# A change to a kernel

A Trainium2 kernel in raw Bass. Each change is traced through the code before it is run; then its result is given, and at the end why.

## The inputs

From the reference program:

~~~python
D_MODEL = 1024
BATCH = 1
SEQ = 1024
DEPTH = 1
GRID_W = 64
CTX_LEN = 256
EPS = 1e-6
ROPE_THETA = 10000.0
Q_BLOCK = 128
BRANCH_WIDTH = D_MODEL // 2
N_BRANCH = 3
DA_HEADS = 4
DA_V_DIM = BRANCH_WIDTH // DA_HEADS
DA_QK_DIM = DA_V_DIM // 2
POOL_WINDOWS = (2, 4, 8, 16)
POOL_GROUPS = 4
POOL_GROUP = BRANCH_WIDTH // POOL_GROUPS
WA_HEAD_DIM = 64
WA_HEADS = BRANCH_WIDTH // WA_HEAD_DIM
WA_KV_HEADS = 2
WA_GROUP = WA_HEADS // WA_KV_HEADS
WA_WINDOW = 128
WA_BLOCK = 128
D_FF = ((8 * D_MODEL + 3 * 256 - 1) // (3 * 256)) * 256
IN_SPLITS = (
    DA_HEADS * 2 * DA_QK_DIM,
    DA_HEADS * 2 * DA_QK_DIM,
    DA_HEADS * DA_V_DIM,
    BRANCH_WIDTH,
    WA_HEADS * WA_HEAD_DIM,
    WA_KV_HEADS * WA_HEAD_DIM,
    WA_KV_HEADS * WA_HEAD_DIM,
    N_BRANCH * D_MODEL,
)
kernel_name = 'hybrid_diffattn_pool_swa_adaln_block'
_drawn_inputs = setup_inputs
def setup_inputs(seed: int = 0) -> dict:
    key = jax.random.key(seed)
    ks = jax.random.split(key, 17)
    def nrm(k, shape, s):
        return jax.random.normal(k, shape, jnp.float32) * s
    return {
        'x': nrm(ks[0], (BATCH, SEQ, D_MODEL), 1.0),
        'c': nrm(ks[1], (BATCH, D_MODEL), 1.0),
        'ctx': nrm(ks[2], (BATCH, CTX_LEN, D_MODEL), 1.0),
        'c_ctx': nrm(ks[3], (D_MODEL,), 1.0),
        'w_ada': nrm(ks[4], (DEPTH, D_MODEL, 6 * D_MODEL), 0.5 * D_MODEL ** -0.5),
        'b_ada': nrm(ks[5], (DEPTH, 6 * D_MODEL), 0.02),
        'norm_g': 1.0 + nrm(ks[6], (DEPTH, 4, D_MODEL), 0.02),
        'w_in': nrm(ks[7], (DEPTH, D_MODEL, IN_WIDTH), D_MODEL ** -0.5),
        'da_lambda': nrm(ks[8], (DEPTH, 4, DA_QK_DIM), 0.1),
        'da_subln_g': 1.0 + nrm(ks[9], (DEPTH, DA_V_DIM), 0.02),
        'pool_w': nrm(ks[10], (DEPTH, POOL_GROUPS, POOL_GROUP, POOL_GROUP), POOL_GROUP ** -0.5),
        'pool_scale': 1.0 + nrm(ks[11], (DEPTH, BRANCH_WIDTH), 0.02),
        'wa_sink': nrm(ks[12], (DEPTH, WA_HEADS), 0.5),
        'w_branch': nrm(ks[13], (DEPTH, N_BRANCH, BRANCH_WIDTH, D_MODEL), BRANCH_WIDTH ** -0.5),
        'w_out': nrm(ks[14], (DEPTH, D_MODEL, D_MODEL), D_MODEL ** -0.5),
        'w_ffn_in': nrm(ks[15], (DEPTH, D_MODEL, 2 * D_FF), D_MODEL ** -0.5),
        'w_ffn_out': nrm(ks[16], (DEPTH, D_FF, D_MODEL), D_FF ** -0.5),
    }
def setup_inputs(seed=0):
    import zlib
    import numpy as np
    out = dict(_drawn_inputs(seed))
    spreads = {}
    factors = {'norm_g': 4.145, 'da_lambda': 5.024, 'da_subln_g': 8.0, 'pool_scale': 8.0, 'wa_sink': 8.0}
    for name, (base, spread) in spreads.items():
        noise = np.random.default_rng([zlib.crc32(name.encode()), seed]).standard_normal(out[name].shape)
        drawn = base * np.exp(spread * noise) if base else spread * noise
        out[name] = jnp.asarray(drawn.astype(out[name].dtype))
    for name, factor in factors.items():
        out[name] = (out[name] * factor).astype(out[name].dtype)
    return out
~~~

## The kernel

This version passes the check below. Parts that the changes do not touch are left out, as marked.

~~~python
import math
from contextlib import ExitStack
import numpy as np
import concourse.bass as bass
from concourse import mybir
F32 = mybir.dt.float32
F32R = mybir.dt.float32r
BF16 = mybir.dt.bfloat16
ALU = mybir.AluOpType
ACT = mybir.ActivationFunctionType
AX = mybir.AxisListType
P = 128
D = 1024
SEQ = 1024
CTX = 256
TOK = SEQ + CTX
KC = D // P
TL = SEQ // P
TT = TOK // P
HALF = 512
NH = SEQ // HALF
GRID_W = 64
# ... lines 23 to 28 left out
WA_KV = 2
WA_GROUP = WA_HEADS // WA_KV
BW = 512
BC = BW // P
# ... lines 33 to 41 left out
def parts_product(pe, out, stat, mov, first, last, onto=False):
# ... lines 43 to 46 left out
class Chain:
    def __init__(self, eng, sem, base=0):
        self.eng, self.sem, self.base, self.n = eng, sem, base, 0
# ... lines 50 to 54 left out
    def link(self, ins):
        self.did(ins)
        self.settle()
# ... lines 58 to 63 left out
        mm = pe.matmul(out, sl, mh, start=False, stop=last)
    return mm
def overlay(nc, skip, name, shape, dtype=F32, side="left"):
    with ExitStack() as held:
        if skip:
            held.enter_context(nc.sbuf_tensor(f"{name}_skip", [P, skip], F32, side=side))
        return held.enter_context(nc.sbuf_tensor(name, shape, dtype, side=side))
def mixer_in(nc, sem, block, banks, io, keep):
# ... lines 72 to 75 left out
    PRODUCTS = 7
    UN = [(c, k) for c in range(3) for k in range(KC)]
    CH = [range(0, 4), range(4, 8), range(8, 10)]
    PAIRS = "ggrgrururgrgr" + "g" * 7
    NP = len(PAIRS)
    order = {kind: [p for p in range(NP) if PAIRS[p] == kind] for kind in "gru"}
    before = lambda kinds, p: sum(PAIRS[i] in kinds for i in range(p))
    assert [len(order[k]) for k in "gru"] == [12, 6, 2]
    with ExitStack() as ctx:
        sb = lambda n, s, d=F32: ctx.enter_context(nc.sbuf_tensor(n, s, d))
# ... lines 86 to 109 left out
        w_hi = [ring[:, i, 0, :, :] for i in range(PRODUCTS)]
        w_lo = [ring[:, i, 1, :, :] for i in range(PRODUCTS)]
# ... lines 112 to 136 left out
        rows = spare[0:2, 512:1024].rearrange("p (a n) -> p a n", a=2)
# ... lines 138 to 140 left out
        small_in, x_in = sem("in_small"), {c: sem(f"in_x{c}") for c in (1, 2)}
# ... lines 142 to 157 left out
        s_ready, w_hi_ready, w_lo_ready, acc_done = sem("pr_s"), sem("pr_w_hi"), sem("pr_w_lo"), sem("pr_acc")
# ... lines 159 to 186 left out
        def _(sp):
# ... lines 188 to 255 left out
            for p in range(NP):
# ... lines 257 to 281 left out
                if PAIRS[p] != "r":
                    dst = io["gates"].rearrange("i m p n -> (i m) p n") if PAIRS[p] == "g" else io["u"]
                    first = 2 * before(PAIRS[p], p)
# ... lines 285 to 394 left out
        def _(act):
# ... lines 396 to 557 left out
            def late_products(p):
# ... lines 559 to 561 left out
                for j in (2, 3):
                    act.wait_ge(late_in[j], 32 + 17 * n + 16)
                    for k in range(KC):
                        ins = act.activation(late_w[j][:, k, :], late_w[j][:, k, :], ACT.Copy, scale=keep["silu_x"][:, k:k + 1])
# ... lines 566 to 651 left out
        def _(v):
# ... lines 653 to 694 left out
            for i in range(2):
                ins = v.tensor_tensor_reduce(out=lamp[:, i, :], in0=lamv[:, 2 * i, :], in1=lamv[:, 2 * i + 1, :],
# ... lines 697 to 834 left out
            def late_sums(p, j, between=lambda: None):
# ... lines 836 to 850 left out
                for k in range(KC):
                    if k == 2:
                        between()
                    for a, out in enumerate(outs):
                        if k == 0:
                            v.wait_ge(late_in[j + a], 32 + 16 * (n // 4 + 1))
                            ins = v.tensor_scalar(out, late_w[j + a][:, 0, :], silu_x[:, 0:1], None, ALU.mult)
                        else:
                            v.wait_ge(dve, ch.n - (a == 0 or k < KC - 1))
                            ins = v.scalar_tensor_tensor(out=out, in0=late_w[j + a][:, k, :], scalar=silu_x[:, k:k + 1], in1=out,
# ... lines 861 to 902 left out
def load_head(io, sp, h, buffers, landed):
    q, k, ks, val = buffers
# ... lines 905 to 910 left out
def window_buffers(keep):
    q, k, ks, val = keep["head0"]
# ... lines 913 to 923 left out
def diff(nc, sem, block, banks, io, keep):
    psum, ident, neg_lam, o, ss = keep["psum"], keep["ident"], keep["neg_lam"], keep["o"], keep["o_ss"]
# ... lines 926 to 928 left out
    with ExitStack() as ctx:
        sb = lambda n, s, d=F32: ctx.enter_context(nc.sbuf_tensor(n, s, d))
# ... lines 931 to 1012 left out
        def _(pool):
# ... lines 1014 to 1017 left out
            for g, w in enumerate(POOL_WINDOWS):
# ... lines 1019 to 1024 left out
                other = win[i]
# ... lines 1026 to 1037 left out
                    nc.clear_and_free_semaphores(keep["past"])
# ... lines 1039 to 1043 left out
        def _(pe):
# ... lines 1045 to 1071 left out
            def products(t, bank):
# ... lines 1073 to 1194 left out
def window(nc, sem, block, banks, io, keep):
    psum, ident, y_hi, y_lo = keep["psum"], keep["ident"], keep["y_hi"], keep["y_lo"]
    o_da, ss, sub_g = keep["o"], keep["o_ss"], keep["sub_g"]
    KU = 2 * TL
    UN = WA_KV * KU
    BAND = 3 * P
    KEYS = CTX + BAND
    GROUPS = 2 * BC
# ... lines 1203 to 1205 left out
    with ExitStack() as ctx:
        sb = lambda n, s, d=F32: ctx.enter_context(nc.sbuf_tensor(n, s, d))
        q_st, k_st, k_sw = window_buffers(keep)
        on = [sb(f"on{j}", [P, 4, P]) for j in range(2)]
# ... lines 1210 to 1227 left out
        passed = sem("wa_passed")
        first = keep["merge_first"]
# ... lines 1230 to 1233 left out
        pw_ready, pooled_ready, late_ready, late_out = sem("wa_pw"), sem("wa_pooled"), sem("wa_late"), sem("wa_late_out")
# ... lines 1235 to 1315 left out
        def _(pe):
# ... lines 1317 to 1357 left out
            def products(u):
# ... lines 1359 to 1393 left out
            def cond_sums(part):
# ... lines 1395 to 1398 left out
                for n in range(KC):
                    mm = pe.matmul(bank[:, n:n + 1], keep["stage"][part][:, n * P:(n + 1) * P], one[:], start=True, stop=True)
                mm.then_inc(turned[b], 1)
            pe.wait_ge(*att["cleared"])
            pe.sem_inc(passed, 1)
            for i in range(STEPS):
                if i < UN:
                    scores(i)
                if i == UN + 1:
                    for s in range(2):
                        pe.wait_ge(exp_done[s], UN + 1)
                    pe.wait_ge(*final("da", GROUPS - 1))
# ... lines 1411 to 1417 stand in the diff
                    turn(i - 1)
                if 0 <= i - 3 < UN:
                    out(i - 3)
# ... lines 1421 to 1425 left out
                        row_sum(n)
                if i in DA_STEPS:
# ... lines 1428 to 1433 stand in the diff
        @block.scalar
        def _(act):
            def exp(u, s):
# ... lines 1437 to 1442 left out
                act.activation(e[u % 2][s][:, 0:keys], psum[:, 2 * s * HALF + CTX:2 * s * HALF + CTX + keys], ACT.Exp, scale=SCALE,
# ... lines 1444 to 1454 left out
            def output_hi(u):
# ... lines 1456 to 1458 left out
                act.activation(y_hi[2][:, kv * 2 + pair, blk * P:(blk + 1) * P], banks[4 + b][:, 0:P], ACT.Copy).then_inc(yc_hi_ready, 1)
            def row_copy(n):
# ... lines 1461 to 1465 left out
                act.activation(out[:, n % NH * HALF:(n % NH + 1) * HALF], banks[4 + b], ACT.Copy).then_inc(sums_read, 1)
                act.wait_ge(sums_read, n + 1)
                act.sem_inc(free[b], 1)
            def da_hi(g):
# ... lines 1470 to 1472 left out
                act.activation(y_part(y_hi, 0, g), banks[4 + b], ACT.Copy, scale=sub_g[:, 0:1]).then_inc(ya_hi_ready, 1)
            def pool_hi(g):
                b, used = slot("pool", g)
                act.wait_ge(turned[b], used + 1)
                act.activation(y_part(y_hi, 1, g), banks[4 + b], ACT.Copy, scale=pscale[:, g // NH:g // NH + 1]).then_inc(pooled_ready, 1)
            act.wait_ge(*att["cleared"])
            act.sem_inc(passed, 1)
            for done in att["exps"]:
                act.wait_ge(*done[0])
            for s in range(2):
                act.sem_inc(exp_done[s], 1)
            act.wait_ge(*att["last_out"])
            for b in range(4):
                act.sem_inc(free[b], 1)
            for i in range(STEPS):
# ... lines 1488 to 1493 stand in the diff
                    sinks(i)
                if 0 <= i - 3 < UN:
# ... lines 1496 to 1501 left out
                        row_copy(n)
                if i in DA_STEPS:
# ... lines 1504 to 1512 stand in the diff
            pool.memset(ones, 1.0).then_inc(ones_ready, 1)
            pool.wait_ge(rows_in, 64)
            ch = Chain(pool, pool_step)
            for i, out in enumerate((gate_row[:], late_row)):
                pool.wait_ge(sums_read, 2 * i + 2)
                ch.link(pool.tensor_tensor(out, out, row_in_sb[2 * i], ALU.add))
                ch.link(pool.tensor_tensor(out, out, row_in_sb[2 * i + 1], ALU.mult))
            pool.sem_inc(late_ready, 1)
# ... lines 1521 to 1533 left out
        def _(v):
# ... lines 1535 to 1553 left out
            def output(u):
# ... lines 1555 to 1561 left out
                v.sem_inc(free[b], 1)
            def copy_out(u, part):
# ... lines 1564 to 1567 left out
                for n0, s, k0, cnt in split_runs(squares(u)[part]):
                    ins = v.tensor_copy(pt[u % 2][:, s, k0:k0 + cnt, :],
                                        banks[4 + b][:, n0 * P:(n0 + cnt) * P].rearrange("p (k n) -> p k n", n=P))
                ins.then_inc(free[b], 1)
# ... lines 1572 to 1582 left out
            def pool_lo(g):
                b, used = slot("pool", g)
                v.wait_ge(pooled_ready, g + 1)
# ... lines 1586 to 1588 left out
            v.wait_ge(*att["cleared"])
            v.sem_inc(passed, 1)
            v.memset(one[:], 1.0).then_inc(one_ready, 1)
            for i in range(STEPS):
                if i - 1 in COND_STEPS:
# ... lines 1594 to 1597 left out
                    ins = v.tensor_tensor(m2[:, n * KC:(n + 1) * KC], banks[4 + b][:, 0:KC], bias_t[:, (3 + n) * KC:(4 + n) * KC], ALU.add)
                    ins.then_inc(free[b], 1)
# ... lines 1600 to 1623 left out
                if i in POOL_STEPS:
                    pool_lo(POOL_STEPS.index(i))
                if i < UN:
                    reciprocals(ch, i)
def split_runs(todo):
    runs = []
    for n, (s, k) in enumerate(todo):
# ... lines 1631 to 1633 left out
            runs.append([n, s, k, 1])
    return runs
def merge_first(nc, sem, banks, keep):
# ... lines 1637 to 1649 stand in the diff
        act.activation(w0_hi[:, i], keep["b_raw"][0][:, i], ACT.Copy).then_inc(first["hi"], 1)
    def lo(pool, i):
        pool.wait_ge(first["hi"], i + 1)
        pool.tensor_tensor(w0_lo[:, i], keep["b_raw"][0][:, i], w0_hi[:, i].bitcast(F32), ALU.subtract).then_inc(first["lo"], 1)
    first["product"], first["act"], first["pool"] = product, hi, lo
    keep["merge_first"] = first
def merge(nc, sem, block, banks, io, keep):
    y_hi, y_lo, m = keep["y_hi"], keep["y_lo"], keep["m"]
    psum, first, done = keep["psum"], keep["merge_first"], keep["branches"]
# ... lines 1659 to 1672 stand in the diff
                sp.dma_start(keep["stage"][j][:], io["w_out"][j * P:(j + 1) * P, :]).then_inc(keep["o_in"][j], 16)
            sp.wait_ge(*done["rows"])
            for j in range(2):
                sp.dma_start(g[j][:], gates[j]).then_inc(g_in[j], 16)
            for t in range(2, KC):
                j = t % 2
                if t == 2:
                    sp.wait_ge(first["lo"], 3)
                else:
                    sp.wait_ge(w_lo_ready, t - 2)
                sp.dma_start(w_raw[j][:], io["w_br"][t]).then_inc(w_in[j], 16)
                sp.wait_ge(m_ready, t - 1)
                sp.dma_start(g[j][:], gates[t]).then_inc(g_in[j], 16)
        @block.tensor
        def _(pe):
# ... lines 1688 to 1695 stand in the diff
                            pe.wait_ge(*done["ring"][b])
                    else:
                        pe.wait_ge(taken, n - 3)
                    for k in range(BC):
                        mm = wide_product(pe, [banks[2 * r + h] for h in range(NH)],
                                          (w_hi[t % 2][:, i, k, :], w_lo[t % 2][:, i, k, :]),
                                          [(y_hi[i][:, k, h * HALF:(h + 1) * HALF], y_lo[i][:, k, h * HALF:(h + 1) * HALF])
                                           for h in range(NH)], k == 0, k == BC - 1)
                    mm.then_inc(acc_done, 1)
        @block.scalar
        def _(act):
            act.wait_ge(*done["rows"])
            for t in range(1, KC):
                act.wait_ge(w_in[t % 2], 16 * (t // 2 + 1))
                if t >= 3:
                    act.wait_ge(acc_done, 3 * (t - 1))
                act.activation(w_hi[t % 2][:], w_raw[t % 2][:], ACT.Copy).then_inc(w_hi_ready, 1)
# ... lines 1713 to 1718 stand in the diff
        def _(v):
            ch = Chain(v, dve)
# ... lines 1721 to 1759 stand in the diff
        x_ready, xn_ready, turned, full_ready, h_ready, sums_done, dve = (
            sem(f"rs_{n}") for n in ("x", "xn", "turned", "full", "h", "sums", "dve"))
        chunk_done, part_hi, part_lo, t2_sum, t4_sum = (sem(f"rs_{n}") for n in ("chunk", "part_hi", "part_lo", "t2_sum", "t4_sum"))
# ... lines 1763 to 1768 left out
        raw = [[stage[j][:].rearrange("p (k c) -> p k c", c=P) for j in range(2)], [own_raw[:, j, :, :] for j in range(2)]]
        i_in = keep["i_in"]
        f_hi = [m_hi[0][:, 0:KH], own_hi[:, 0], own_hi[:, 1], m_hi[0][:, KH:KC], m_hi[1][:, 0:KH], m_hi[1][:, KH:KC], own_hi[:, 2]]
        f_lo = [m_lo[0][:, 0:KH], own_lo[:, 0], own_lo[:, 1], m_lo[0][:, KH:KC], m_lo[1][:, 0:KH], m_lo[1][:, KH:KC], own_lo[:, 2]]
# ... lines 1773 to 1780 left out
        fw_hi_ready, fw_lo_ready, s_ready, prod_done, t1_ready, p5_ready, z_ready, u2_ready, fx_ready, silu_ready, f_ready, fdve = (
            sem(f"fi_{n}") for n in ("w_hi", "w_lo", "s", "acc", "t1", "p5", "z", "u2", "x", "silu", "f", "dve"))
# ... lines 1783 to 1807 left out
        def pairs(eng, step, own=1):
            for p in range(1, own):
                step(p, p)
            with eng.Fori((own - 1) // 2, FC // 2 - 1) as it:
                for j in range(2):
                    step(it * 2 + (1 + j), 1 + j)
# ... lines 1814 to 1831 stand in the diff
            sp.wait_ge(chunk_done, 6)
            for j in range(2):
                sp.dma_start(raw[1][j], w_ff[1, j]).then_inc(i_in[1], 16)
# ... lines 1835 to 1838 left out
            def step(p, q):
                if q:
                    sp.wait_ge(fw_lo_ready, p * PRODUCTS + PRODUCTS)
                else:
                    sp.wait_ge(m_lo_ready, TL + 1)
# ... lines 1844 to 1853 left out
            for p in (FC - 2, FC - 1):
                if p == FC - 2:
                    sp.wait_ge(fw_lo_ready, (FC - 1) * PRODUCTS)
                    for j in range(2):
                        sp.dma_start(stage[j][:], io["w_ffn_out"][j * P:(j + 1) * P, :]).then_inc(keep["u_in"][j], 16)
# ... lines 1859 to 1865 left out
        def _(pe):
            BANK = (0, 2, 3, 0, 1, 2, 3)
            ONTO = (3, 5, 6)
            def turn(t):
# ... lines 1870 to 1875 stand in the diff
            def product(i, q, ready=lambda k: None):
                mh, ml = MOVING[i]
                for k in range(KH):
                    ready(k)
# ... lines 1880 to 1892 stand in the diff
                                           k == 0, k == KC - 1)
                    if t == LAST and k < KC - 1:
                        mm.then_inc(chunk_done, 1)
                mm.then_inc(acc_done, 1)
                if t:
                    turn(t - 1)
            pe.wait_ge(m_lo_ready, TL + 1)
            pe.wait_ge(taken, TL - 1)
            pe.wait_ge(h_ready, FH)
            product(0, 0).then_inc(prod0, 1)
            pe.wait_ge(t1_ready, 1)
            product(3, 0).then_inc(prod0, 1)
# ... lines 1905 to 1910 left out
            pe.wait_ge(taken, TL)
            product(1, 0).then_inc(prod0, 1)
            pe.wait_ge(w0_lo, w0_at(2))
            pe.wait_ge(part_lo, 2 * FH)
            product(2, 0).then_inc(prod0, 1)
            pe.wait_ge(w0_lo, w0_at(4))
            pe.wait_ge(t_lo_ready[T2], 1)
            product(4, 0, lambda k: pe.wait_ge(t2b_lo_ready, k // 2 + 1)).then_inc(prod0, 1)
            pe.wait_ge(w0_lo, w0_at(6))
            pe.wait_ge(z_ready, 1)
            product(6, 0, lambda k: pe.wait_ge(t_lo_ready[T4], k + 1)).then_inc(prod0, 1)
            pe.wait_ge(w0_lo, w0_at(5))
            product(5, 0, lambda k: pe.wait_ge(t_lo_ready[B22], k + 1)).then_inc(prod0, 1)
            pe.wait_ge(prod0, PRODUCTS)
            pe.sem_inc(prod_done, PRODUCTS + 1)
            pe.wait_ge(full_ready, KC * TL)
            def step(p, q):
                for i in range(1 if q == 1 else 0, PRODUCTS):
# ... lines 1929 to 1935 left out
                    product(i, q).then_inc(prod_done, 1)
# ... lines 1937 to 1943 left out
        def _(act):
            def cut_m(t):
                if t >= 2:
                    act.wait_ge(acc_done, t - 1)
                act.activation(m_hi[t % 2][:], m[:, :, t * P:(t + 1) * P], ACT.Copy).then_inc(m_hi_ready, 1)
            def square(t):
                act.wait_ge(acc_done, t + 1)
# ... lines 1951 to 1967 left out
            def cut_ff():
                act.wait_ge(acc_done, LAST)
                act.wait_ge(i_in[0], 32)
                act.activation(m_hi[0][:], raw[0][0], ACT.Copy).then_inc(m_hi_ready, 1)
            def t1_hi(t):
                if t == FH:
                    act.wait_ge(m_lo_ready, TL)
                act.wait_ge(sums_done, 2 * (t - FH) + 1)
                act.activation(t1_part[0][:, :, first_half(t)], h2[:, 0:KH, first_half(t)], ACT.Copy).then_inc(part_hi, 1)
            def t3_hi(t):
                act.wait_ge(sums_done, 2 * (t - FH) + 2)
                act.activation(t3_part[0][:, :, first_half(t)], h2[:, 0:KH, second_half(t)], ACT.Copy).then_inc(part_hi, 1)
            def first_weight_hi(i):
                if sums(i):
                    act.wait_ge(s_ready, sums(i))
                act.activation(f_hi[i], source(0, i), ACT.Copy).then_inc(w0_hi, 1)
            def weight_hi(p, q, i):
# ... lines 1985 to 1991 left out
                else:
                    act.wait_ge(prod_done, n - PRODUCTS + 1)
# ... lines 1994 to 2002 stand in the diff
                if t + 2 < TL:
                    cut_m(t + 2)
# ... lines 2005 to 2021 left out
            act.sem_inc(fw_hi_ready, PRODUCTS)
# ... lines 2023 to 2028 left out
            def first_product(p, q):
                act.wait_ge(prod_done, p * PRODUCTS + 1)
                act.wait_ge(u2_ready, p)
                act.activation(t1, banks[4 * (q % 2)], ACT.Copy).then_inc(t1_ready, 1)
            def second_product(p, q):
# ... lines 2034 to 2040 left out
                act.activation(z[:], banks[4 * (q % 2) + 2], ACT.Copy).then_inc(p5_ready, 1)
# ... lines 2042 to 2051 left out
            def step(p, q):
                first_product(p, q)
                if q == FC - 1:
                    second_product(p, q)
                    act.wait_ge(*keep["ffn"]["three"])
# ... lines 2057 to 2093 left out
        def _(pool):
            def cut_m(t):
                pool.wait_ge(m_hi_ready, t + 1)
                nc.gpsimd.tensor_tensor(m_lo[t % 2][:], m[:, :, t * P:(t + 1) * P], m_hi[t % 2][:].bitcast(F32),
                                        ALU.subtract).then_inc(m_lo_ready, 1)
            def half_sums(t):
# ... lines 2100 to 2104 left out
                if t == LAST - 1:
                    pool.sem_inc(fw_lo_ready, PRODUCTS)
# ... lines 2107 to 2116 left out
            def t_part_lo(n, ks, at, hi, done):
                pool.wait_ge(t_hi_ready[n], hi)
                pool.tensor_tensor(t_lo[:, n, ks, at], src[n][:, ks, at], t_hi[:, n, ks, at].bitcast(F32), ALU.subtract)\
                    .then_inc(done, 1)
            def step(p, q):
                if q == FC - 1:
                    early["pool"](pool, 0)
                    early["pool"](pool, 1)
# ... lines 2125 to 2130 stand in the diff
            half_sums(FH)
            pool.wait_ge(m_hi_ready, TL + 1)
            nc.gpsimd.tensor_tensor(m_lo[0][:], raw[0][0], m_hi[0][:].bitcast(F32), ALU.subtract).then_inc(m_lo_ready, 1)
# ... lines 2134 to 2150 left out
        def _(v):
# ... lines 2152 to 2179 left out
            def s2(p, q):
# ... lines 2181 to 2183 left out
                else:
                    v.wait_ge(m_lo_ready, TL + 1)
                v.wait_ge(s_ready, p * 4 + 2)
                v.tensor_tensor(gate[:, 0:KH], up[:, 0:KH], gate[:, 0:KH], ALU.subtract).then_inc(s_ready, 1)
            def s4(p, q):
                gate, up = raw[q % 2]
                if q:
# ... lines 2191 to 2202 stand in the diff
                v.wait_ge(ss_ready, 2 * t + 1)
                v.tensor_scalar(ss[:, t % 2, 0:1], ss[:, t % 2, 0:1], 1.0 / D, EPS, ALU.mult, ALU.add).then_inc(mean_ready, 1)
                v.wait_ge(root_ready, 2 * t + 1)
                ch.link(v.reciprocal(root(0), root(0)))
                if t:
                    v.wait_ge(turned, t)
                ch.link(v.scalar_tensor_tensor(out=xn[:], in0=acc, scalar=root(0), in1=row[:], op0=ALU.mult, op1=ALU.mult))
                v.sem_inc(taken, 1)
                v.wait_ge(x_in[t % 2], 16 * (t // 2 + 1))
                v.tensor_tensor(x[t % 2][:], x[t % 2][:], xn[:], ALU.add).then_inc(x_ready, 1)
# ... lines 2213 to 2216 left out
                v.tensor_scalar(ss[:, t % 2, 1:2], ss[:, t % 2, 1:2], 1.0 / D, EPS, ALU.mult, ALU.add).then_inc(mean_ready, 1)
# ... lines 2218 to 2220 left out
                v.tensor_scalar(xn[:], x[t % 2][:], root(1), None, ALU.mult).then_inc(xn_ready, 1)
# ... lines 2222 to 2256 left out
            def t_part_lo(n, ks, at, hi, done):
                v.wait_ge(t_hi_ready[n], hi)
                v.tensor_tensor(t_lo[:, n, ks, at], src[n][:, ks, at], t_hi[:, n, ks, at].bitcast(F32), ALU.subtract).then_inc(done, 1)
# ... lines 2260 to 2314 left out
            v.sem_inc(f_ready, 4)
# ... lines 2316 to 2324 left out
def ffn_out_buffers(nc, sem, io, keep):
    with ExitStack() as ctx:
        sb = lambda n, s, d=F32: ctx.enter_context(nc.sbuf_tensor(n, s, d))
        T, BUFS = 4, 4
        b = {"y": [sb(f"u_y{t}", [P, D]) for t in range(T)], "x": [sb(f"u_x{t}", [P, D]) for t in range(T)],
             "row": sb("late_row", [P, D]), "junk": sb("u_junk", [P, D], BF16), "ss": sb("u_ss", [P, 2 * T])}
        late = [[sb(f"u_{n}{j}", [P, w], F32R) for j in (2, 3)] for n, w in (("hi", D), ("lo", D), ("fhi", HALF), ("flo", HALF))]
    T_HI = KC * HALF
    first = [[overlay(nc, T_HI + D * (2 * j + n), f"u_{part}{j}", [P, D], F32R, "right") for j in range(2)]
# ... lines 2334 to 2339 left out
    w_raw, w_in = keep["stage"], keep["u_in"]
# ... lines 2341 to 2343 left out
        act.activation(b["w_hi"][k][:], w_raw[k][:], ACT.Copy).then_inc(b["w_hi_sem"], 1)
# ... lines 2345 to 2352 left out
        v.tensor_tensor(b["w_lo"][k][:], w_raw[k][:], b["w_hi"][k][:].bitcast(F32), ALU.subtract).then_inc(b["w_lo_sem"], 1)
# ... lines 2354 to 2360 left out
def ffn_out(nc, sem, block, banks, io, keep):
    psum, f_raw, f_in, w_raw, w_in = keep["psum"], keep["f_raw"], keep["f_in"], keep["stage"], keep["u_in"]
    T = 4
# ... lines 2364 to 2366 left out
    with ExitStack() as ctx:
        b = keep["ffn_out"]
        w_hi, w_lo, f_hi, f_lo, y, x, row, junk, ss = (b[n] for n in ("w_hi", "w_lo", "f_hi", "f_lo", "y", "x", "row", "junk", "ss"))
        before = keep["ffn"]
        x_in, row_in = [sem(f"fo_x_in{t}") for t in range(T)], sem("fo_row_in")
        w_hi_ready, w_lo_ready, f_hi_ready, f_lo_ready, acc_k = (b[n + "_sem"] for n in ("w_hi", "w_lo", "f_hi", "f_lo", "acc_k"))
        acc_done = sem("fo_acc")
# ... lines 2374 to 2393 left out
        def _(sp):
# ... lines 2395 to 2411 left out
            w_out = io["w_ffn_out"].rearrange("(k p) n -> k p n", p=P)
# ... lines 2413 to 2505 left out
        def _(v):
            def cut(c, k, q):
                s, j = place(c, k, q)
                v.wait_ge(w_hi_ready, s + 1)
                v.tensor_tensor(w_lo[j][:], w_raw[(q + c * FC) % 2][:], w_hi[j][:].bitcast(F32), ALU.subtract)\
                 .then_inc(w_lo_ready, 1)
            ch = Chain(v, dve)
            def scale(c):
                v.wait_ge(row_in, 16)
                for t in range(T):
# ... lines 2516 to 2518 left out
                    v.tensor_scalar(one, one, 1.0 / D, EPS, ALU.mult, ALU.add).then_inc(mean_ready, 1)
# ... lines 2520 to 2529 left out
def tables():
    f = np.float32
    rows = SEQ // GRID_W
# ... lines 2533 to 2576 left out
def program(nc, io, upto=99):
    with ExitStack() as ctx:
        lasting = lambda name: ctx.enter_context(nc.semaphore(name))
        taken = []
        def sem(name):
            taken.append(nc.alloc_semaphore(name=name))
            return taken[-1]
        tensor = lambda stack, n, s, d=F32, side="left": stack.enter_context(nc.sbuf_tensor(n, s, d, side=side))
        psum = ctx.enter_context(nc.psum_tensor("psum", [P, 8 * HALF], F32))
        banks = [psum[:, i * HALF:(i + 1) * HALF] for i in range(8)]
        keep = {"psum": psum, "silu_x": tensor(ctx, "silu_x", [P, KC]), "ident": tensor(ctx, "ident", [P, P]),
                "neg_lam": tensor(ctx, "neg_lam", [P, 1]), "sub_g": tensor(ctx, "sub_g_sb", [P, 1]),
                "gate_row": tensor(ctx, "gate_row", [P, D]),
                "A2": tensor(ctx, "A2", [P, KC]), "B2": tensor(ctx, "B2", [P, KC])}
# ... lines 2591 to 2604 left out
        both = ctx.enter_context(ExitStack())
        block = both.enter_context(nc.Block())
# ... lines 2607 to 2610 left out
        live = [keep["products"][0], keep["last_gate"][0]] + [out[0] for out in keep["gates_out"]] + \
               [keep["last_reads"][n] for n in ("c11", "u2", "c12", "c21", "c22")]
        keep["past"] = [s for s in taken if all(s is not other for other in live)]
        taken[:] = [s for s in taken if all(s is not other for other in keep["past"])]
        keep["stage"] = [tensor(ctx, f"stage{j}", [P, D]) for j in range(2)]
        keep["late_rows"] = tensor(attention, "late_rows", [P, 2 * D], F32, "right")
        keep["o"] = tensor(attention, "o", [P, DA_HEADS * TL, P], F32, "right")
        keep["o_ss"] = tensor(attention, "o_squares", [P, DA_HEADS * TL], F32, "right")
        keep["wa_const"] = {n: tensor(attention, f"wa_{n}", [P, w], d, "right") for n, w, d in
                            (("ident_r", P, F32R), ("mask_r", 3 * P, F32R), ("sink", WA_HEADS, F32), ("nsink", WA_HEADS, F32),
                             ("pscale", BC, F32))}
        rest = keep["gate_row"][:, HALF:]
        keep["cond_small"] = [rest[:, 0:6 * KC], rest[:, 6 * KC:10 * KC].rearrange("p (a k) -> p a k", k=KC),
# ... lines 2624 to 2629 stand in the diff
        if upto < 5:
            both.close()
            return
        keep["b_in"] = [lasting(f"b_in{j}") for j in range(2)]
        if True:
            keep["b_raw"] = [tensor(ys, f"b_raw{j}", [P, 3, BC, P]) for j in range(2)]
            for j, part in enumerate(("hi", "lo")):
                if j == 0:
                    keep["rows"] = overlay(nc, 0, "rows", [P, 4, D])
                    keep["early"] = overlay(nc, 4 * D, "early", [P, 2 * D])
                y0 = tensor(ys, f"y_{part}0", [P, BC, SEQ], F32R)
# ... lines 2641 to 2655 stand in the diff
            with ExitStack() as h2:
                keep["h2"] = tensor(h2, "h2", [P, KC, SEQ])
                keep["b1_hi"] = tensor(h2, "b1_hi", [P, KC, HALF], F32R)
                keep["b1_lo"] = tensor(h2, "b1_lo", [P, KC, HALF], F32R)
                for n in ("cut_hi", "cut_lo"):
                    keep[n] = [tensor(h2, f"{n}{j}", [P, KC, P], F32R) for j in range(2)]
# ... lines 2662 to 2672 stand in the diff
    laid = lay_out(**inputs)
    laid.update(tables())
    nc = bacc.Bacc("TRN2", target_bir_lowering=False, num_devices=1)
    io = {k: nc.dram_tensor(f"in_{k}", a.shape, mybir.dt.from_np(a.dtype), kind="ExternalInput").ap()
          for k, a in laid.items()}
    for k, shape in SCRATCH.items():
        io[k] = nc.dram_tensor(f"{k}_dram", shape, F32, kind="Internal").ap()
    io["out"] = nc.dram_tensor("out", [SEQ, D], F32, kind="ExternalOutput").ap()
    program(nc, io)
    result = run_bass_kernel_spmd(nc, [{f"in_{k}": a for k, a in laid.items()}], core_ids=[0])
    return result.results[0]["out"].reshape(1, SEQ, D)
~~~

## The check

Each version is built for the chip and then run in the instruction-level simulator with its race detector on. The run must end, and the outputs must be finite and agree with the reference within bounds. A version can fail by a data race, a semaphore race, a deadlock, NaN or inf, wrong values, a read of memory that it has not written, or a refusal by the build. The simulator fills memory that was never written with NaN and refuses most reads of bytes that still belong to an earlier tile.

## Change 1, to the kernel above

~~~diff
--- before.py
+++ after.py
@@ -1411,7 +1411,7 @@
                     first["product"](pe, 0)
                 if i == UN + 2:
                     pe.wait_ge(*final("pool", GROUPS - 1))
-                    first["product"](pe, 1)
+                    first["product"](pe, 1, range(2))
                 if 0 <= i - 2 < UN:
                     products(i - 2)
                 if 0 <= i - 1 < UN:
@@ -1428,6 +1428,7 @@
                     turn_da(DA_STEPS.index(i))
                 if i in POOL_STEPS:
                     pool_product(POOL_STEPS.index(i))
+            first["product"](pe, 1, range(2, BC))
             for b in range(2):
                 pe.wait_ge(*last_use(b))
             pe.wait_ge(*final("out", UN - 1))
@@ -1488,6 +1489,10 @@
                 if i < UN:
                     exp(i, 0)
                     exp(i, 1)
+                if UN - 2 <= i <= UN:
+                    if i == UN - 2:
+                        act.wait_ge(pooled_ready, GROUPS)
+                    first["act"](act, i - UN + 2)
                 if 0 <= i - 1 < UN:
                     copy_out(i - 1)
                 if i < UN:
@@ -1504,9 +1509,6 @@
                     da_hi(DA_STEPS.index(i))
                 if i in POOL_STEPS:
                     pool_hi(POOL_STEPS.index(i))
-                if i == UN:
-                    for n in range(3):
-                        first["act"](act, n)
         @block.gpsimd
         def _(pool):
             pool.wait_ge(*att["products"])
@@ -1637,13 +1639,14 @@
     w0_hi, w0_lo = keep["w0_parts"]
     y_hi, y_lo = keep["y_hi"], keep["y_lo"]
     first = {"hi": sem("mg_w0_hi"), "lo": sem("mg_w0_lo"), "acc": sem("mg_acc")}
-    def product(pe, i):
+    def product(pe, i, ks=range(BC)):
         pe.wait_ge(first["lo"], i + 1)
-        for k in range(BC):
+        for k in ks:
             mm = wide_product(pe, [banks[2 * i + n] for n in range(NH)], (w0_hi[:, i, k, :], w0_lo[:, i, k, :]),
                               [(y_hi[i][:, k, n * HALF:(n + 1) * HALF], y_lo[i][:, k, n * HALF:(n + 1) * HALF])
                                for n in range(NH)], k == 0, k == BC - 1)
-        mm.then_inc(first["acc"], 1)
+        if k == BC - 1:
+            mm.then_inc(first["acc"], 1)
     def hi(act, i):
         if i == 0:
             act.wait_ge(keep["b_in"][0], 16)
@@ -1659,14 +1662,17 @@
     with ExitStack() as ctx:
         sb = lambda n, s, d=F32: ctx.enter_context(nc.sbuf_tensor(n, s, d))
         w_raw, w_in = keep["b_raw"], keep["b_in"]
-        w_hi = [sb(f"b_hi{j}", [P, 3, BC, P], F32R) for j in range(2)]
-        w_lo = [sb(f"b_lo{j}", [P, 3, BC, P], F32R) for j in range(2)]
+        w_hi, w_lo = zip(*[[sb(f"b_{n}{j}", [P, 3, BC, P], F32R) for n in ("hi", "lo")] for j in range(2)])
         g = [sb(f"b_g{j}", [P, 3, SEQ]) for j in range(2)]
         tmp = sb("b_tmp", [P, SEQ])
         g_in = [sem(f"mg_g_in{j}") for j in range(2)]
         w_hi_ready, w_lo_ready, m_ready, taken, dve = (sem(f"mg_{n}") for n in ("w_hi", "w_lo", "m", "taken", "dve"))
         acc_done = first["acc"]
         gates = io["gates"].rearrange("i m p n -> m p i n")
+        order = lambda t: (2, 0, 1) if t == KC - 1 else (0, 1, 2)
+        keep["merge"] = {"rows": (m_ready, KC), "early_rows": (m_ready, KC - 1), "products": (acc_done, 3 * KC),
+                         "branch2": (acc_done, 3 * KC - 2), "branch0": (acc_done, 3 * KC - 1), "tile6": (acc_done, 3 * KC - 3),
+                         "banks": [(taken, 3 * KC - 3 + r) for r in range(4)], "cleared": (w_lo_ready, KC - 1)}
         @block.sync
         def _(sp):
             for j in range(2):
@@ -1688,8 +1694,8 @@
             first["product"](pe, 2)
             for t in range(1, KC):
                 pe.wait_ge(w_lo_ready, t)
-                for i in range(3):
-                    n = 3 * t + i
+                for a, i in enumerate(order(t)):
+                    n = 3 * t + a
                     r = n % 4
                     if n == 3:
                         for b in (2, 3):
@@ -1713,6 +1719,9 @@
         @block.gpsimd
         def _(pool):
             for t in range(1, KC):
+                if t == 4:
+                    pool.wait_ge(m_ready, 2)
+                    nc.clear_and_free_semaphores(keep["past_branches"])
                 pool.wait_ge(w_hi_ready, t)
                 pool.tensor_tensor(w_lo[t % 2][:], w_raw[t % 2][:], w_hi[t % 2][:].bitcast(F32), ALU.subtract).then_inc(w_lo_ready, 1)
         @block.vector
@@ -1721,39 +1730,41 @@
             for t in range(KC):
                 out = m[:, t, :]
                 v.wait_ge(g_in[t % 2], 16 * (t // 2 + 1))
-                for i in range(3):
-                    n = 3 * t + i
+                for a, i in enumerate(order(t)):
+                    n = 3 * t + a
                     r = n % 4
                     v.wait_ge(acc_done, n + 1)
-                    ins = v.tensor_tensor(out if i == 0 else tmp[:], psum[:, 2 * r * HALF:2 * (r + 1) * HALF],
+                    ins = v.tensor_tensor(out if a == 0 else tmp[:], psum[:, 2 * r * HALF:2 * (r + 1) * HALF],
                                           g[t % 2][:, i, :], ALU.mult)
                     ins.then_inc(taken, 1)
                     v.wait_ge(taken, n + 1)
-                    if i == 1:
+                    if a == 1:
                         ch.link(v.tensor_tensor(out, out, tmp[:], ALU.add))
-                    if i == 2:
+                    if a == 2:
                         v.tensor_tensor(out, out, tmp[:], ALU.add).then_inc(m_ready, 1)
                         v.wait_ge(m_ready, t + 1)
 def residual_ffn_in(nc, sem, block, banks, io, keep):
     psum, ident, m, h2, b1_hi, b1_lo = (keep[n] for n in ("psum", "ident", "m", "h2", "b1_hi", "b1_lo"))
     A2, B2, row = keep["A2"], keep["B2"], keep["gate_row"]
-    RAW = 4
     FH = TL // 2
     PRODUCTS = 7
     LAST = TL - 1
     stage = keep["stage"]
     with ExitStack() as ctx:
         sb = lambda n, s, d=F32: ctx.enter_context(nc.sbuf_tensor(n, s, d))
-        w_in = keep["o_in"] + [sem(f"rs_w_in{j}") for j in (2, 3)]
+        w_in = keep["o_in"] + [sem(f"rs_w_in{j}") for j in range(2, 6)]
+        before, passed, m_first = keep["merge"], sem("rs_passed"), sem("rs_m_first")
+        FIRST = (0, 1, 5, 6, 2, 3, 4, 7)
+        PLACE = {0: 0, 1: 1, 5: 2, 6: 3, 2: 4, 3: 5, 4: 0, 7: 1}
+        chunk_at = lambda k: FIRST.index(k) + 1
         with ExitStack() as first:
             fb = lambda n, s, d=F32: first.enter_context(nc.sbuf_tensor(n, s, d))
             w_hi, w_lo = fb("o_hi", [P, KC, D], F32R), fb("o_lo", [P, KC, D], F32R)
             x = [fb(f"o_x{j}", [P, D]) for j in range(2)]
             junk, xn = fb("o_junk", [P, D], BF16), fb("o_xn", [P, D])
-            full = fb("o_full", [P, KC, P])
             ss, rs = fb("o_ss", [P, 2, 2]), fb("o_rs", [P, 2, 2])
         m_hi, m_lo = keep["cut_hi"], keep["cut_lo"]
-        w_raw = [w[:] for w in stage] + [xn[:], full[:].rearrange("p k q -> p (k q)")]
+        w_raw = [w[:] for w in stage] + [keep["o_raw"][:, j, :] for j in range(4)]
         x_in, x_out = ([sem(f"rs_{n}{j}") for j in range(2)] for n in ("x_in", "x_out"))
         w_hi_ready, w_lo_ready, m_hi_ready, m_lo_ready = (sem(f"rs_{n}") for n in ("w_hi", "w_lo", "m_hi", "m_lo"))
         acc_done, ss_ready, mean_ready, root_ready, taken = (sem(f"rs_{n}") for n in ("acc", "ss", "mean", "root", "taken"))
@@ -1814,18 +1825,24 @@
             step(FC - 1, FC - 1)
         @block.sync
         def _(sp):
-            for k in range(2, KC):
-                if k >= RAW:
-                    sp.wait_ge(w_lo_ready, k - RAW + 1)
-                sp.dma_start(w_raw[k % RAW], io["w_out"][k * P:(k + 1) * P, :]).then_inc(w_in[k % RAW], 16)
+            sp.wait_ge(*before["cleared"])
+            sp.sem_inc(passed, 1)
+            sp.wait_ge(*before["branch0"])
+            for k in FIRST[2:]:
+                if PLACE[k] < 2:
+                    sp.wait_ge(w_lo_ready, PLACE[k] + 1)
+                sp.dma_start(w_raw[PLACE[k]], io["w_out"][k * P:(k + 1) * P, :]).then_inc(w_in[PLACE[k]], 16)
+            sp.wait_ge(*before["rows"])
+            for t in range(2):
+                sp.dma_start(x[t][:], io["x"][t * P:(t + 1) * P, :]).then_inc(x_in[t], 16)
             for j in range(2):
-                sp.wait_ge(w_lo_ready, KC - RAW + 1 + j)
+                sp.wait_ge(w_lo_ready, KC - 1 + j)
                 sp.dma_start(raw[0][j], w_ff[0, j]).then_inc(i_in[0], 16)
             for t in range(TL):
                 if t >= 2:
                     sp.wait_ge(x_out[t % 2], 16 * (t // 2))
                     sp.wait_ge(xn_ready, t - 1)
-                sp.dma_start(x[t % 2][:], io["x"][t * P:(t + 1) * P, :]).then_inc(x_in[t % 2], 16)
+                    sp.dma_start(x[t % 2][:], io["x"][t * P:(t + 1) * P, :]).then_inc(x_in[t % 2], 16)
                 if t:
                     sp.wait_ge(x_ready, t)
                     sp.dma_start(io["x_mid"][t - 1], x[(t - 1) % 2][:]).then_inc(x_out[(t - 1) % 2], 16)
@@ -1870,6 +1887,8 @@
                 pe.wait_ge(xn_ready, t + 1)
                 if t >= 2:
                     pe.wait_ge(full_ready, KC * (t - 1))
+                else:
+                    pe.wait_ge(*before["banks"][2 + t])
                 for k in range(KC):
                     mm = pe.transpose(turned_x(t, k), xn[:, k * P:(k + 1) * P], ident[:])
                 mm.then_inc(turned, 1)
@@ -1880,13 +1899,22 @@
                     mm = parts_product(pe, banks[4 * (q % 2) + BANK[i]], (f_hi[i][:, k, :], f_lo[i][:, k, :]),
                                        (mh[:, k, :], ml[:, k, :]), k == 0 and i not in ONTO, k == KH - 1, i in ONTO)
                 return mm
+            pe.wait_ge(*before["cleared"])
+            pe.sem_inc(passed, 1)
             for t in range(TL):
-                pe.wait_ge(m_lo_ready, t + 1)
-                if t >= 2:
+                if t == 0:
+                    pe.wait_ge(m_first, 2)
+                else:
+                    pe.wait_ge(m_lo_ready, t + 1)
+                if t < 2:
+                    pe.wait_ge(*before["banks"][t])
+                else:
                     pe.wait_ge(taken, t - 1)
-                for k in range(KC):
+                for k in FIRST if t == 0 else range(KC):
                     if t == 0:
-                        pe.wait_ge(w_lo_ready, k + 1)
+                        pe.wait_ge(w_lo_ready, chunk_at(k))
+                        if k == KC - 1:
+                            pe.wait_ge(m_lo_ready, 1)
                     for n in range(NH):
                         mm = parts_product(pe, banks[2 * (t % 2) + n], (m_hi[t % 2][:, k, :], m_lo[t % 2][:, k, :]),
                                            (w_hi[:, k, n * HALF:(n + 1) * HALF], w_lo[:, k, n * HALF:(n + 1) * HALF]),
@@ -1994,9 +2022,19 @@
                 act.activation(f_hi[i], source(q, i), ACT.Copy).then_inc(fw_hi_ready, 1)
             def t_part_hi(n, ks, at):
                 act.activation(t_hi[:, n, ks, at], src[n][:, ks, at], ACT.Copy).then_inc(t_hi_ready[n], 1)
-            for k in range(KC):
-                act.wait_ge(w_in[k % RAW], 16 * (k // RAW + 1))
-                act.activation(w_hi[:, k, :], w_raw[k % RAW], ACT.Copy).then_inc(w_hi_ready, 1)
+            act.wait_ge(*before["cleared"])
+            act.sem_inc(passed, 1)
+            act.wait_ge(*before["branch2"])
+            for k in FIRST:
+                if k == FIRST[2]:
+                    act.wait_ge(*before["branch0"])
+                    act.wait_ge(*before["early_rows"])
+                    act.activation(m_hi[0][:, 0:KC - 1, :], m[:, 0:KC - 1, 0:P], ACT.Copy).then_inc(m_first, 1)
+                if k == KC - 1:
+                    act.wait_ge(*before["products"])
+                act.wait_ge(w_in[PLACE[k]], 16 if k in FIRST[:6] else 32)
+                act.activation(w_hi[:, k, :], w_raw[PLACE[k]], ACT.Copy).then_inc(w_hi_ready, 1)
+            act.wait_ge(*before["rows"])
             cut_m(1)
             for t in range(LAST):
                 square(t)
@@ -2125,6 +2163,20 @@
                     return
                 for i in range(PRODUCTS):
                     weight_lo(p + 1, q + 1, i)
+            def weight_low(k):
+                pool.wait_ge(w_hi_ready, chunk_at(k))
+                pool.wait_ge(w_lo_ready, chunk_at(k) - 1)
+                pool.tensor_tensor(w_lo[:, k, :], w_raw[PLACE[k]], w_hi[:, k, :].bitcast(F32), ALU.subtract).then_inc(w_lo_ready, 1)
+            pool.sem_inc(passed, 1)
+            pool.wait_ge(*before["tile6"])
+            weight_low(0)
+            weight_low(1)
+            pool.wait_ge(m_first, 1)
+            pool.tensor_tensor(m_lo[0][:, 0:KC - 1, :], m[:, 0:KC - 1, 0:P], m_hi[0][:, 0:KC - 1, :].bitcast(F32),
+                               ALU.subtract).then_inc(m_first, 1)
+            pool.wait_ge(*before["early_rows"])
+            weight_low(5)
+            weight_low(6)
             pool.wait_ge(m_lo_ready, 1)
             for t in range(1, TL):
                 cut_m(t)
@@ -2191,12 +2243,16 @@
                     v.wait_ge(fw_lo_ready, p * PRODUCTS + 4)
                 v.wait_ge(s_ready, p * 4 + 3)
                 v.tensor_tensor(gate[:, KH:KC], gate[:, KH:KC], gate[:, 0:KH], ALU.subtract).then_inc(s_ready, 1)
-            v.tensor_copy(m_hi[0][:], m[:, :, 0:P]).then_inc(m_hi_ready, 1)
+            v.wait_ge(*before["cleared"])
+            v.sem_inc(passed, 1)
+            v.tensor_copy(m_hi[0][:, KC - 1, :], m[:, KC - 1, 0:P]).then_inc(m_hi_ready, 1)
             v.wait_ge(m_hi_ready, 1)
-            v.tensor_tensor(m_lo[0][:], m[:, :, 0:P], m_hi[0][:].bitcast(F32), ALU.subtract).then_inc(m_lo_ready, 1)
-            for k in range(KC):
-                v.wait_ge(w_hi_ready, k + 1)
-                v.tensor_tensor(w_lo[:, k, :], w_raw[k % RAW], w_hi[:, k, :].bitcast(F32), ALU.subtract).then_inc(w_lo_ready, 1)
+            v.tensor_tensor(m_lo[0][:, KC - 1, :], m[:, KC - 1, 0:P], m_hi[0][:, KC - 1, :].bitcast(F32), ALU.subtract)\
+             .then_inc(m_lo_ready, 1)
+            for k in FIRST[4:]:
+                v.wait_ge(w_hi_ready, chunk_at(k))
+                v.wait_ge(w_lo_ready, chunk_at(k) - 1)
+                v.tensor_tensor(w_lo[:, k, :], w_raw[PLACE[k]], w_hi[:, k, :].bitcast(F32), ALU.subtract).then_inc(w_lo_ready, 1)
             for t in range(TL):
                 acc = psum[:, 2 * (t % 2) * HALF:2 * (t % 2 + 1) * HALF]
                 root = lambda i: rs[:, t % 2, i:i + 1]
@@ -2624,6 +2680,7 @@
                               rest[:, 10 * KC:12 * KC]]
         keep["cond_in"] = sem("da_cond_in")
         keep["wa_const_in"], keep["wa_const_ready"] = sem("wa_const_in"), sem("wa_const")
+        keep["o_raw"] = overlay(nc, 2 * BC * SEQ + 2 * 3 * BC * P, "o_raw", [P, 4, D])
         ys = ctx.enter_context(ExitStack())
         keep["y1"] = [tensor(ys, f"y_{part}1", [P, BC, SEQ], F32R) for part in ("hi", "lo")]
         diff(nc, sem, block, banks, io, keep)
@@ -2641,15 +2698,15 @@
                 keep[f"y_{part}"] = [y0, keep["y1"][j]]
             for part in ("hi", "lo"):
                 keep[f"y_{part}"].append(tensor(ys, f"y_{part}2", [P, BC, SEQ], F32R))
+            past = list(taken)
             merge_first(nc, sem, banks, keep)
+            merge_sems = [s for s in taken if all(s is not other for other in past)]
             window(nc, sem, block, banks, io, keep)
+            keep["past_branches"] = [s for s in taken if all(s is not other for other in merge_sems)]
             keep["o_in"] = [lasting(f"o_in{j}") for j in range(2)]
             attention.close()
             merge(nc, sem, block, banks, io, keep)
             ys.close()
-            both.close()
-            nc.clear_and_free_semaphores(taken)
-            nc.all_engine_barrier()
             for n in ("i_in", "u_in"):
                 keep[n] = [sem(f"{n}{j}") for j in range(2)]
             ffn_out_buffers(nc, sem, io, keep)
@@ -2662,11 +2719,9 @@
                 keep["m_parts"] = overlay(nc, 0, "m_parts", [P, 2, 2, KH, HALF], F32R, "right")
                 keep["f_raw"] = [overlay(nc, KC * SEQ + j * HALF, f"u_f{j}", [P, HALF], F32, "right") for j in range(2)]
                 keep["f_in"] = [sem(f"fo_f_in{j}") for j in range(2)]
-                ffn = ctx.enter_context(ExitStack())
-                ffn_block = ffn.enter_context(nc.Block())
-                residual_ffn_in(nc, sem, ffn_block, banks, io, keep)
-        ffn_out(nc, sem, ffn_block, banks, io, keep)
-        ffn.close()
+                residual_ffn_in(nc, sem, block, banks, io, keep)
+        ffn_out(nc, sem, block, banks, io, keep)
+        both.close()
 def kernel(**inputs):
     import concourse.bacc as bacc
     from concourse.bass_utils import run_bass_kernel_spmd
~~~

### Trace

1. The hunks in order:
 - Window PE: branch product 1 is split into k=0,1 at UN+2 and k=2,3 after the loop (banks 2,3).
 - Window ScalarE: `first["act"]` moves from the end of step UN to steps UN-2..UN, behind `pooled_ready`.
 - `merge_first`: `product` takes `ks` and increments only at k==3.
 - Merge: buffer order hi0,lo0,hi1,lo1; tile 7 order (2,0,1); the `keep["merge"]` thresholds; Pool clears `past_branches` at t==4.
 - Residual: `full` dropped, six raw slots, `FIRST`/`PLACE`, new semaphores `passed`, `m_first`; new waits on SP, PE, ScalarE, Pool, VectorE.
 - Program: `o_raw` overlay; block close, clear and barrier removed; one block to the end.

2. Split product. Banks 2 and 3 get start at k=0 and stop at k=3. `first["acc"]` rises once, since k ends at 1 in the first call. Other window work printed uses `banks[4 + b]`, and scores end at step UN-1, before UN+2. The accumulation survives the gap.

3. Moved `first["act"]`. UN=2*16=32, so the calls come at i=30,31,32 with n=0,1,2. At i=30 ScalarE waits `pooled_ready` >= 8, which its own `pool_hi` raises. If POOL_STEPS reached 30 this would hang; the definition of POOL_STEPS is left out, as is the placement of `w0_parts`. Nothing printed decides it.

4. Semaphore clear. Pool waits `m_ready` >= 2. That needs g_in for t=1, so SP is past `done["rows"]`; acc_done 6, so PE is past `done["ring"]`; w_hi for t=1, so ScalarE is past `done["rows"]`. The four other engines wait `cleared` = (w_lo_ready, 7) before touching the residual's semaphores, and Pool raises that to 7 only at t=7, after the clear. `first` semaphores are excluded and `o_in`, `b_in` are lasting. This is ordered on every engine.

5. Addresses, in floats from the base of `ys`: y1 0..8192, b_raw 8192..11264, y_hi0 11264..15360, y_lo0 ..19456, y_hi2 ..23552, y_lo2 ..27648, b_hi0 ..29184, b_lo0 ..30720, b_hi1 ..32256, b_lo1 ..33792, g0 ..36864, g1 ..39936, tmp ..40960. This assumes the left-out lines add nothing between. `o_raw` skips 8192+3072=11264, so it lies exactly on y_hi0. SP waits `branch0` = 23, and order (2,0,1) makes branch 0 the 23rd product. The last read of y_hi0 precedes the load.

6. Residual: h2 0..8192, b1 ..16384, cut_hi 16384..18432, cut_lo ..20480, o_hi 20480..28672, o_lo 28672..36864, x from 36864.
 - w_hi chunks 0..6 cover 20480..27648: the tail of y_lo0 is not touched, only y_hi2/y_lo2. ScalarE waits `branch2`=22. Chunk 7 lies on b_hi0 and waits `products`.
 - w_lo chunks 0,1 are 28672..30720, tile 6's b_hi0/b_lo0; Pool waits `tile6`=21.
 - w_lo 5,6 are 33792..35840, g0; Pool waits `early_rows`=7.
 - w_lo 2,3,4,7 are written by VectorE, which has already waited acc_done 24.
 - m_hi[0] and m_lo[0] lie on y_lo0; ScalarE waits `branch0`, Pool follows through m_first.
 - x lies on g1; SP waits `rows`.
 All aliases are covered.

7. Raw slots. PLACE: 0→0, 1→1, 5→2, 6→3, 2→4, 3→5, 4→0, 7→1. The reload of slot 0 waits w_lo_ready 1, slot 1 waits 2, and chunks 0 and 1 are the first and second. The ScalarE waits are 16 for the first six, 32 for chunks 4 and 7. The stage reloads wait 7 and 8: chunk 4 is seventh, chunk 7 eighth. `w_lo_ready` has two writers, but each increment waits `chunk_at(k) - 1`, so they form one chain.

8. PSUM. The last four merge products n=20..23 have r=0..3. banks[r] = taken >= 21+r, i.e. n=20+r consumed. PE t=0 uses banks 0,1 after 21; t=1 banks 2,3 after 22; the transposes wait 23 and 24. `turned_x` is left out; the thresholds suit banks 4..7. Start comes at k=0 and stop at k=7, the ends of FIRST.

9. `m_first`: ScalarE raises to 1, Pool waits 1 and raises to 2, PE waits 2. One possible meaning for each value. PE additionally waits m_lo_ready 1 before k=7, so the last chunk of m is covered on its side.

10. `m_hi_ready` also has two writers. VectorE: `v.tensor_copy(m_hi[0][:, KC - 1, :], ...).then_inc(m_hi_ready, 1)`, then `v.wait_ge(m_hi_ready, 1)`, then the subtraction that reads m_hi[0] chunk 7. ScalarE: `cut_m(1)`, whose only wait inside is for t >= 2, writes m_hi[1] and increments the same semaphore. Is VectorE's increment ordered before ScalarE's? In the earlier code, ScalarE needed w_in for k >= 4, which needed w_lo_ready from VectorE, issued after its own m_hi wait; so the order held.

11. Now follow ScalarE to `cut_m(1)`: `cleared` (Pool), `branch2`, `branch0` (PE), `early_rows` (VectorE m_ready 7), `products` (PE), w_in of each slot, `rows` (m_ready 8). The w_in of chunks 5,6,2,3 need only branch0 at SP. Chunks 4 and 7 need w_lo_ready 1 and 2, raised by Pool's `weight_low(0)`, `weight_low(1)`, which wait on ScalarE and PE. The last VectorE event in this chain is m_ready 8, incremented before VectorE's tensor_copy. Nothing in the chain follows that copy's increment.

12. So after m_ready 8 both increments are unordered, and VectorE's wait for 1 can be met by ScalarE's `cut_m(1)` with the copy not finished. The Trainium skill says VectorE's own issue order does not make a same-engine read-after-write safe, so that wait is the only guard for m_hi[0] chunk 7. In time the VectorE copy of 128 elements would likely finish first, before a 1024-element activation, so the values would probably be right. The missing order is there all the same. Pool's `cut_m(1)` wait for 2 needs both increments and is sound.

13. Weighing: memory aliases, banks, the clear and the raw slots close. The open items are POOL_STEPS (unseen) and the m_hi_ready ordering, which is visible in the printed lines. A semaphore check by ordering should report a wait that VectorE's or ScalarE's increment can meet. A data race on m_hi[0] chunk 7 is the same fault's consequence and ranks behind it. The forecast is a semaphore race on `m_hi_ready`.

Verdict before the run: it fails with a semaphore race (chance of passing: 18 in 100).

### Result

The version failed with a semaphore race.

~~~text
SemaphoreRace: Activation (I-13739) increments semaphore 203:rs_m_hi from 1 to 2 and is not ordered after DVE (I-14322)'s wait for it >= 1, which can be met by DVE (I-14320) (incremented it to 1) and also by this update: on hardware the wait may pass after either.
~~~

## Trying a fix

Steps 10 to 12 found this fault. `rs_m_hi` is `m_hi_ready`: DVE I-14320 is the copy of chunk 7, I-14322 its wait for 1, Activation I-13739 `cut_m(1)`. A repair must place `cut_m(1)` after that wait; VectorE's first `m_lo_ready` increment follows it.

~~~diff
--- before.py
+++ after.py
@@ -2036,4 +2036,5 @@
                 act.activation(w_hi[:, k, :], w_raw[PLACE[k]], ACT.Copy).then_inc(w_hi_ready, 1)
             act.wait_ge(*before["rows"])
+            act.wait_ge(m_lo_ready, 1)
             cut_m(1)
             for t in range(LAST):
~~~

Only VectorE's subtraction can raise `m_lo_ready` to 1, and it is issued after the wait for `m_hi_ready` >= 1. Pool raises `m_lo_ready` to 2 only after `m_hi_ready` reaches 2, so the new wait has one meaning. VectorE's subtraction needs nothing from ScalarE after the new wait, so no cycle forms. No space changes. The remaining risk is a second fault in unprinted lines, such as a buffer hazard on the overlays; the printed handovers close, so passing is likelier. Chance of passing: 80 in 100.

The patched version passed the check.

The run confirms that the wait closes the reported race in the simulator (the patched version was not run on a chip). It cures the fault. The sentence above, "A repair must place `cut_m(1)` after that wait", is too strong: placing it after VectorE's counted increment is enough, so `act.wait_ge(m_hi_ready, 1)` at the same place would also do. The patch orders slightly more than that: it also places `cut_m(1)` after VectorE's chunk 7 subtraction.

## Why change 1 failed

For a wait for at least a count, an increment that it did not count is safe when ordered after the wait, or after the increments that the wait counted; it races when it is ordered after neither and the wait can be met by it in place of a counted one. The message states the failing case. Before the change, ScalarE's copies into `w_hi` for k >= 4 waited for SP's loads, which waited for `w_lo_ready`, which VectorE alone raised, behind its own wait.

On a chip, a wait met early would leave the subtraction unguarded, and the DVE page says its DRAIN does not make a same-engine read-after-write safe. The 128-element copy would likely finish before ScalarE's 1024-element cut, so harm is unclear (not run).

The trace in hindsight. The forecast was right, and steps 10 to 12 decided it. Recounted, the thresholds 21, 22, 23 and 24, the 11264-float skip and the raw-slot order hold. Step 3 rested on the left-out `POOL_STEPS` and placement of `w0_parts`, step 5 on nothing being allocated between the printed buffers, and step 8 on the left-out `turned_x`. The patched version keeps those lines unchanged, so its pass settles those doubts in the simulator.

To carry over. When a change moves or reorders the waits in front of an engine's increment, list every engine that raises that semaphore and check that the later increment is still ordered after each wait for a lower count, or after the increments which that wait counted. Here the removed order came through the old reload waits on `w_lo_ready`, which VectorE alone used to raise.
